# A change to a kernel

A Trainium2 kernel in raw Bass. Each change is traced through the code before it is run; then its result is given, and at the end why.

## The inputs

From the reference program:

~~~python
D_MODEL = 2048
BATCH = 1
SEQ = 512
DEPTH = 2
DEC_BATCH = 8
DEC_SEQ = 1
PAST_LEN = 4096
PAGE_SIZE = 128
HEAD_DIM = 128
H_HG = 4
H_ML = 6
H_RT = 6
W_HG = H_HG * HEAD_DIM
W_ML = H_ML * HEAD_DIM
W_RT = H_RT * HEAD_DIM
D_MIX = W_HG + W_ML + W_RT
CONV_W = 4
HG_CHUNK = 16
CHUNK = 64
ROPE_BASE = 10000.0
EPS = 1e-6
COL_SIZES = (W_HG, W_HG, W_HG,
             W_ML, W_ML, W_ML, H_ML, H_ML,
             W_RT, W_RT, W_RT,
             D_MIX)
N_IN = sum(COL_SIZES)
kernel_name = 'hymba_hgrn2_mlstm_retnet_step'
_drawn_inputs = setup_inputs
def setup_inputs(seed: int = 0) -> dict:
    key = jax.random.key(seed)
    ks = jax.random.split(key, 24)
    def nrm(k, shape, s):
        return s * jax.random.normal(k, shape, dtype=jnp.float32)
    return {
        'x_prompt': nrm(ks[0], (BATCH, SEQ, D_MODEL), 1.0),
        'x_sample': nrm(ks[1], (DEC_BATCH, DEC_SEQ, D_MODEL), 1.0),
        'state_hgrn': nrm(ks[2], (DEPTH, DEC_BATCH, H_HG, HEAD_DIM, HEAD_DIM), 0.5),
        'state_mlstm_C': nrm(ks[3], (DEPTH, DEC_BATCH, H_ML, HEAD_DIM, HEAD_DIM), 0.5),
        'state_mlstm_n': nrm(ks[4], (DEPTH, DEC_BATCH, H_ML, HEAD_DIM), 0.5),
        'state_mlstm_m': nrm(ks[5], (DEPTH, DEC_BATCH, H_ML), 1.0),
        'state_mlstm_conv': nrm(ks[6], (DEPTH, DEC_BATCH, CONV_W - 1, 2 * W_ML), 1.0),
        'state_ret': nrm(ks[7], (DEPTH, DEC_BATCH, H_RT, HEAD_DIM, HEAD_DIM), 0.5),
        'c_prompt': nrm(ks[8], (BATCH, D_MODEL), 1.0),
        'c_sample': nrm(ks[9], (DEC_BATCH, D_MODEL), 1.0),
        'g_norm': 1.0 + nrm(ks[10], (DEPTH, D_MODEL), 0.02),
        'w_ada': nrm(ks[11], (DEPTH, D_MODEL, 3 * D_MODEL), 0.5 * D_MODEL ** -0.5),
        'b_ada': nrm(ks[12], (DEPTH, 3 * D_MODEL), 0.02),
        'w_in': nrm(ks[13], (DEPTH, D_MODEL, N_IN), D_MODEL ** -0.5),
        'hgrn_lb': nrm(ks[14], (DEPTH, W_HG), 1.0),
        'mlstm_conv_w': nrm(ks[15], (DEPTH, CONV_W, 2 * W_ML), CONV_W ** -0.5),
        'mlstm_conv_b': nrm(ks[16], (DEPTH, 2 * W_ML), 0.02),
        'mlstm_b_i': nrm(ks[17], (DEPTH, H_ML), 0.1),
        'mlstm_b_f': jnp.linspace(3.0, 6.0, H_ML, dtype=jnp.float32)[None, :] + nrm(ks[18], (DEPTH, H_ML), 0.1),
        'mlstm_skip': 1.0 + nrm(ks[19], (DEPTH, W_ML), 0.02),
        'w_gn': 1.0 + nrm(ks[20], (DEPTH, D_MIX), 0.02),
        'w_out': nrm(ks[21], (DEPTH, D_MIX, D_MODEL), D_MIX ** -0.5),
        'g_final': 1.0 + nrm(ks[22], (D_MODEL,), 0.02),
    }
def setup_inputs(seed=0):
    import zlib
    import numpy as np
    out = dict(_drawn_inputs(seed))
    spreads = {}
    factors = {'mlstm_skip': 8.0, 'w_gn': 8.0, 'g_final': 2.826}
    for name, (base, spread) in spreads.items():
        noise = np.random.default_rng([zlib.crc32(name.encode()), seed]).standard_normal(out[name].shape)
        drawn = base * np.exp(spread * noise) if base else spread * noise
        out[name] = __import__('jax').numpy.asarray(drawn.astype(out[name].dtype))
    for name, factor in factors.items():
        out[name] = (out[name] * factor).astype(out[name].dtype)
    return out
~~~

## The kernel

This version passes the check below. Parts that the changes do not touch are left out, as marked.

~~~python
from contextlib import ExitStack
import numpy as np
import concourse.bass as bass
from concourse import mybir
F32 = mybir.dt.float32
F32R = mybir.dt.float32r
U8 = mybir.dt.uint8
ALU = mybir.AluOpType
ACT = mybir.ActivationFunctionType
P = 128
DEPTH, D, T, NS, HD = 2, 2048, 512, 8, 128
KB = D // P
TOK = T + NS
HALF = TOK // 2
# ... lines 15 to 17 left out
NH = H_HG + H_ML + H_RT
# ... lines 19 to 24 left out
CONV_W = 4
PAD = CONV_W - 1
# ... lines 27 to 30 left out
ADA_N = 512
ADA_GROUPS = 2 * D // ADA_N
ADA_K = 2
ADA_PIECES = KB // ADA_K
ADA_SLOTS = 5
ADA_PAIRS = ADA_GROUPS * ADA_PIECES // 2
# ... lines 37 to 41 left out
TILES = 4 * NH + KB
# ... lines 43 to 46 left out
N_PRM = R_LB + DEPTH * H_HG
# ... lines 48 to 62 left out
def stores_before(g):
    l, h = divmod(g, NH)
    per_layer = 3 + sum(STORES[k] for k in KINDS)
    return l * per_layer + 1 + sum(STORES[k] for k in KINDS[:h]) + (2 if h > FIRST_ML else 0)
# ... lines 67 to 99 left out
def program(nc, x_prompt, x_sample, st_hg, st_c, st_n, st_m, st_conv, st_rt, c_prompt, c_sample, g_norm,
# ... lines 101 to 103 left out
    with ExitStack() as ctx:
        def sb(name, *shape, dt=F32):
            return ctx.enter_context(nc.sbuf_tensor(name, list(shape), dt))
        def sem(name):
            return ctx.enter_context(nc.semaphore(name))
        pj = ctx.enter_context(nc.psum_tensor("pj", [P, 4, 512], F32))
        mx = ctx.enter_context(nc.psum_tensor("mx", [P, 4, 512], F32))
        cst = sb("cst", P, N_CST)
        lmask = sb("lmask", P, LEVELS * 128, dt=U8)
        with nc.sbuf_tensor("rows", [P, 2 * KB * TOK], F32) as rows_t:
            pass
        hh = sb("hh", P, KB, TOK, dt=F32R)
        hl = sb("hl", P, KB, TOK, dt=F32R)
        o = sb("o", P, KB, TOK)
# ... lines 118 to 120 left out
        whi = sb("whi", P, 2, KB * P, dt=F32R)
        wlo = sb("wlo", P, 2, KB * P, dt=F32R)
        xv = sb("xv", P, 2 * (PAD + TOK) + 3 * TOK)
        x0, x1 = xv[:, 0:PAD + TOK], xv[:, PAD + TOK:2 * (PAD + TOK)]
        v, q, k = (xv[:, 2 * PAD + m * TOK:2 * PAD + (m + 1) * TOK] for m in (2, 3, 4))
        t1, t2, t3, t4 = (sb(n, P, TOK) for n in ("t1", "t2", "t3", "t4"))
# ... lines 127 to 131 left out
        z, zw = sb("z", P, TOK), sb("zw", P, TOK)
        a = t1[:, 0:T].rearrange("p (c t) -> p c t", c=NC)
        kt = t2[:, 0:T].rearrange("p (c t) -> p c t", c=NC)
# ... lines 135 to 142 left out
        levf = lev[:].rearrange("p a b -> p (a b)")
        q_pairs = levf[:, 0:2 * HD]
        rope_t = levf[:, 2 * HD:2 * HD + 2 * TOK]
        iw = levf[:, 2 * HD + 2 * TOK:2 * HD + 2 * TOK + T]
        hc2 = sb("hc", P, 2, N_HC)
        cvr = sb("cvr", NS * PAD, 2, HD)
        cvc = sb("cvc", P, 2, NS * PAD)
        cvo = sb("cvo", PAD + NS, 2, HD)
# ... lines 151 to 160 left out
        gate_a = levf[:, LEVELS * T - 512:LEVELS * T]
        gate_sum = sb("gate_sum", P, 4, P)
# ... lines 163 to 165 left out
        sct = sb("sct", P, KB, 32)
        mod = sb("mod", P, 3 * KB, 9)
        ag = sb("ag", P, KB, 9)
        gw = sb("gw", P, KB, 2 * H_ML)
        gb = sb("gb", P, 2)
        g_i, g_f, g_log, g_b, g_m, g_u, g_src, g_floor, g_diag = (o[0:H_ML, n, :] for n in (15, 14, 13, 12, 11, 9, 8, 7, 6))
        gcol = sb("gcol", P, H_ML, 4, NC)
        gs = sb("gs", P, H_ML, 3)
        gsb = sb("gsb", P, H_ML, NS)
        g8 = sb("g8", H_ML, 12, NS)
        g4 = sb("g4", H_ML, 4, NC)
        m6 = sb("m6", H_ML, NS)
# ... lines 178 to 184 stand in the diff
        ssum = cst[:, C_SUM:C_SUM + 9]
        spare = sem("spare")
        lm_taken, const_in, x_in, prm_in, gates_in = sem("lm_taken"), sem("const_in"), sem("x_in"), sem("prm_in"), sem("gates_in")
        c_in, lm_in = sem("c_in"), sem("lm_in")
        piece_in = [sem(f"piece_in{j}") for j in range(12)]
        piece_used, block_taken, block_tr = sem("piece_used"), sem("block_taken"), sem("block_tr")
        gate_in = [sem(f"gate_in{j}") for j in range(2)]
        gate_used, gate_added, gate_tr, gate_ready = sem("gate_used"), sem("gate_added"), sem("gate_tr"), sem("gate_ready")
        ada_used = sem("ada_used")
        adb_in = [sem(f"adb_in{j}") for j in range(ADA_SLOTS)]
        raw_in = [sem(f"raw_in{j}") for j in range(2)]
        hi_done, lo_done = sem("hi_done"), sem("lo_done")
# ... lines 197 to 202 stand in the diff
        silu_log, silu_sig, silu_exp = sem("silu_log"), sem("silu_sig"), sem("silu_exp")
        sct_made, sct_ready, sct_taken = sem("sct_made"), sem("sct_ready"), sem("sct_taken")
        init_done, lb_diff, lb_ln = sem("init_done"), sem("lb_diff"), sem("lb_ln")
        lb_log, lb_exp = sem("lb_log"), sem("lb_exp")
        prm_tr, prm_taken = sem("prm_tr"), sem("prm_taken")
        ada_taken, ada_sum = sem("ada_taken"), sem("ada_sum")
        ms_ready, rs_made = sem("ms_ready"), sem("rs_made")
        sq_acc, sq_sum = sem("sq_acc"), sem("sq_sum")
        h_hi, hn_ready, h_ready, hs_ready = sem("h_hi"), sem("hn_ready"), sem("h_ready"), sem("hs_ready")
        taken = sem("taken")
        out_added = sem("out_added")
        head_done = sem("head_done")
        ps = {n: sem("p_" + n) for n in ("score", "tr", "u", "o", "back", "cback",
                                         "conv", "bcast", "ostr")}
        vs = {n: sem("v_" + n) for n in ("qk", "a", "chain", "ss", "ho", "blk", "lev", "pred",
                                         "conv_q", "conv_k", "ls", "lsz", "r", "qd", "osc", "nrow", "kw", "d1", "var")}
        as_ = {n: sem("a_" + n) for n in ("vt", "kt", "sr", "l1", "kk", "cvc", "iw",
                                          "cvo", "dt", "lg", "silu", "lgz", "z", "ct", "rs")}
        gsem = {n: sem("g_" + n) for n in ("proj", "a1", "v1", "a2", "tr", "col", "v2")}
        stored, hist_in, rope_in = sem("stored"), sem("hist_in"), sem("rope_in")
        state_in, nrow_in, hc_in = ([sem(f"{n}{j}") for j in range(2)] for n in ("state_in", "nrow_in", "hc_in"))
        fin_n, fin_t, out_st = sem("fin_n"), sem("fin_t"), sem("out_st")
        fin_acc, fin_sum, fin_ms, fin_rs = sem("fin_acc"), sem("fin_sum"), sem("fin_ms"), sem("fin_rs")
        fin_act, fin_dve = sem("fin_act"), sem("fin_dve")
        xrow = rows_t[:, 0:4 * D].rearrange("p (b d) -> p b d", b=4)
        half_h = KB * TOK // 2
# ... lines 229 to 235 left out
        def fin_bank(i):
            return (mx[:, 0], mx[:, 1], pj[:, 0], pj[:, 1], mx[:, 2], pj[:, 2], pj[:, 3])[i % 7]
# ... lines 238 to 242 left out
        def fin_freed(e, i):
            e.wait_ge(fin_dve if i % 2 else fin_act, i // 2 + 1)
        def scorec(l, h, x):
            per = [LEVELS + 1 if k == "hg" else 1 for k in KINDS]
            return l * sum(per) + sum(per[:h]) + x
        def fold(m):
            if m == 0:
                return t3[:, 0:T]
            if m == LEVELS:
                return sm[:, 16:16 + NC]
            return dt[:, T - (T >> (m - 1)):T - (T >> m)]
        def kdec(m):
# ... lines 255 to 264 stand in the diff
            return 3 * (h - FIRST_ML) + x
        def head_of(l, h):
            kind = KINDS[h]
            i = KINDS[:h].count(kind)
            return kind, i, i + l * COUNT[kind], l * NH + h, l * TILES + 4 * h
        def same_parity(g):
            l, h = divmod(g, NH)
            return sum(KINDS[x % NH] == KINDS[h] and x % 2 == g % 2 for x in range(g + 1))
        def o_ready(e, l, kb):
            if kb < LOW_FIRST:
                e.wait_ge(o_lo_first, l * LOW_FIRST + kb + 1)
            else:
                e.wait_ge(o_lo, l * (KB - LOW_FIRST) + kb - LOW_FIRST + 1)
        def high_of(t):
            return whi_third if t % TILES == 2 else whi[:, t % 2, :]
# ... lines 280 to 283 left out
        def _(e):
            def load(t, par, src):
                e.wait_ge(lo_done, t - 1)
                for b in range(2):
                    e.dma_start(raw[:, 2 * par + b, :].rearrange("p (k n) -> p k n", k=KB // 2),
                                src[:, b * KB // 2:(b + 1) * KB // 2, :]).then_inc(raw_in[par], 16)
# ... lines 290 to 307 left out
            def first_piece(p):
                at = piece_at[piece_slot[p]]
# ... lines 310 to 312 left out
                elif piece_slot[p] in (6, 7, 8, 9):
                    e.wait_ge(xt_ready, KB)
                wa = w_ada[0].rearrange("(k p) n -> p k n", p=P)
                if p < KB:
                    src, dst = wa[:, p, 0:D], at
                else:
                    b, k = divmod(p - KB, KB // 2)
                    src = wa[:, 2 * k:2 * k + 2, D + b * D // 2:D + (b + 1) * D // 2]
                    dst = at.rearrange("p (k n) -> p k n", k=2)
# ... lines 322 to 327 left out
            for p in range(FIRST_PIECES):
# ... lines 329 to 331 left out
                if p == 11:
                    e.dma_start(levf[:, 0:LEVELS * 128], lm_d).then_inc(lm_in, 16)
# ... lines 334 to 336 left out
            for l in range(DEPTH):
                wi = w_in[l].rearrange("(k p) n -> p k n", p=P)
                wo = w_out[l].rearrange("(k p) n -> p k n", p=P)
                if l:
                    e.wait_ge(lo_done, l * TILES)
# ... lines 342 to 347 left out
                e.dma_start(conv_s[l, :, 0:PAD - 1, :], st_conv[l, :, 1:PAD, :]).then_inc(stored, 16)
                state = {"hg": (st_hg, hg_s), "ml": (st_c, c_s), "rt": (st_rt, rt_s)}
                def fetch(h):
                    kind, i, n, g, _t = head_of(l, h)
                    e.wait_ge(stored, 16 * stores_before(g - 1 if h else g))
                    e.wait_ge(head_done, g)
# ... lines 354 to 364 left out
                def store(h):
                    kind, i, n, g, _t = head_of(l, h)
                    if h == FIRST_ML:
                        e.dma_start(m_p[l].rearrange("b h -> h b"), g4[:, 3, NC - 1:NC],
                                    allow_slow_non_contiguous=True).then_inc(stored, 16)
                        e.dma_start(m_s[l].rearrange("b h -> h b"), g8[:, 3, :],
                                    allow_slow_non_contiguous=True).then_inc(stored, 16)
                    if kind == "ml":
                        e.wait_ge(as_["cvo"], n + 1)
                        for j in range(2):
                            cs = slice(i * HD + j * W_ML, (i + 1) * HD + j * W_ML)
                            e.dma_start(conv_p[l, 0, :, cs], cvo[0:PAD, j, :]).then_inc(stored, 16)
                            e.dma_start(conv_s[l, :, PAD - 1, cs], cvo[PAD:PAD + NS, j, :]).then_inc(stored, 16)
                    e.wait_ge(vs["ss"], g + 1)
                    e.dma_start(state[kind][1][l, :, i].rearrange("b k v -> k b v"), ss2[:, g % 2]).then_inc(stored, 16)
                    if kind == "ml":
                        e.wait_ge(vs["nrow"], n + 1)
                        for s in range(2):
                            e.dma_start(n_s[l, s::2, i, :], nr2[s:GR:32, g % 2, :]).then_inc(stored, 16)
                        e.dma_start(n_p[l, 0, i:i + 1].rearrange("h d -> d h"), st[:, NC - 1, HD:HD + 1],
                                    allow_slow_non_contiguous=True).then_inc(stored, 16)
                        e.wait_ge(as_["ct"], n + 1)
                        e.dma_start(c_p[l, 0, i], ct[:]).then_inc(stored, 16)
                    else:
                        e.wait_ge(vs["chain"], g + 1)
                        out = hg_p if kind == "hg" else rt_p
                        e.dma_start(out[l, 0, i], st[:, NC - 1, 0:HD]).then_inc(stored, 16)
# ... lines 392 to 397 left out
                for h in range(NH):
                    kind, i, n, g, t = head_of(l, h)
                    cols, slot = COLS[kind], BASE[kind] + i
                    load(t + 2, 0, wi[:, :, i * HD + cols[2]:(i + 1) * HD + cols[2]])
                    load(t + 3, 1, wi[:, :, COL_Z + slot * HD:COL_Z + (slot + 1) * HD])
                    if h == 0:
# ... lines 404 to 406 left out
                        else:
                            e.wait_ge(out_added, l * KB)
                        e.dma_start(y_kept[l], o[:].rearrange("p k t -> p (k t)")).then_inc(y_saved, 16)
                    def gate_load(x):
# ... lines 411 to 413 left out
                        if session == 0:
                            e.wait_ge(prm_taken, 2 * (l + 1))
                            e.wait_ge(head_done, l * NH + FIRST_ML + 1)
                        e.wait_ge(gate_used, l * SESSIONS + session)
                        block, k = divmod(session, 8)
                        for j, at in enumerate((gate_a, gate_b)):
                            e.dma_start(at, w_ada[l].rearrange("(k p) n -> p k n", p=P)
                                        [:, 2 * k + j, 2 * D + 512 * block:2 * D + 512 * (block + 1)]).then_inc(gate_in[j], 16)
                    gate_load(0)
                    if h:
                        store(h - 1)
                    if h + 1 < NH:
                        fetch(h + 1)
                    if h == FIRST_ML:
                        e.wait_ge(head_done, l * NH + FIRST_ML + 1)
                        e.dma_start(rope_t, rope_d).then_inc(rope_in, 16)
                    for j in range(2):
                        if h + 1 < NH:
                            nk, ni = KINDS[h + 1], KINDS[:h + 1].count(KINDS[h + 1])
                            c0 = COLS[nk][j] + ni * HD
                            load(t + 4 + j, j, wi[:, :, c0:c0 + HD])
                        else:
                            load(t + 4 + j, j, wo[:, :, j * P:(j + 1) * P])
# ... lines 437 to 472 stand in the diff
                fin_freed(e, last)
                if b == 4:
                    e.dma_start(y_s.rearrange("b t d -> (b t) d"), ysrow).then_inc(out_st, 16)
                else:
                    e.dma_start(y_p[0, b * P:(b + 1) * P, :], yrow[:, b, :]).then_inc(out_st, 16)
            e.wait_ge(out_st, 80)
            e.wait_ge(stored, 16 * (stores_before(DEPTH * NH) - 1))
        @block.gpsimd
        def _(e):
            def low(t, par):
                e.wait_ge(hi_done, t + 1)
                if t % TILES == 2:
                    e.wait_ge(tile_done, t - 1)
                w = raw[:, 2 * par:2 * par + 2, :].rearrange("p a b -> p (a b)")
                for c in range(LOW_CUT):
                    cs = slice(c * KB * P // LOW_CUT, (c + 1) * KB * P // LOW_CUT)
                    last = e.tensor_tensor(wlo[:, par, cs], w[:, cs], high_of(t)[:, cs].bitcast(F32), ALU.subtract)
                last.then_inc(lo_done, 1)
            def low_o(l, kb):
                e.wait_ge(o_hi, l * KB + kb + 1)
                e.tensor_tensor(hl[:, kb, :], o[:, kb, :], hh[:, kb, :].bitcast(F32), ALU.subtract).then_inc(o_lo, 1)
            for l in range(DEPTH):
# ... lines 495 to 507 left out
        def _(e):
            def quarter(par, part, ready=None, parts=4):
                for kb in range(KB // parts * part, KB // parts * (part + 1)):
                    if ready is not None:
                        ready(kb)
                    for m, (w, x) in enumerate(((whi, hh), (whi, hl), (wlo, hh))):
                        for b in range(2):
                            last = e.matmul(pj[:, 2 * par + b, 0:HALF], w[:, par, kb * P:(kb + 1) * P],
                                            x[:, kb, b * HALF:(b + 1) * HALF],
                                            start=(kb == 0 and m == 0), stop=(kb == KB - 1 and m == 2))
                return last
            def tr(out, src, n):
                return e.transpose(out, src, cst[0:n, C_ID:C_ID + n])
# ... lines 521 to 525 left out
            for kb in range(KB):
                last = tr(mx[:, 2, kb * 9:kb * 9 + 9], crow[:, kb * P:(kb + 1) * P], 9)
            last.then_inc(sct_ready, 1)
            e.wait_ge(x_in, 32)
            for kb in range(KB):
                last = tr(mx[:, 3, kb * NS:(kb + 1) * NS], srow[:, kb * P:(kb + 1) * P], NS)
            last.then_inc(sct_ready, 1)
            for kb in range(KB):
                if kb >= 4:
                    e.wait_ge(xt_taken, kb - 3)
                for b in range(4):
                    last = tr(pj[:, kb % 4, b * P:(b + 1) * P], xrow[:, b, kb * P:(kb + 1) * P], P)
# ... lines 538 to 540 left out
            def norm(n):
# ... lines 542 to 544 left out
                for b in range(2):
                    last = e.matmul(mx[:, (2, 3)[b] if n == 0 else (0, 3)[b], 0:HALF], ones,
                                    zw[:, b * HALF:(b + 1) * HALF], start=True, stop=True)
                last.then_inc(sq_sum, 1)
            for l in range(DEPTH):
                t0 = l * TILES
                def params():
                    e.wait_ge(prm_in, 128)
                    tr(mx[:, 1, 0:N_PRM], prow[0:N_PRM, :], N_PRM)
                    tr(mx[:, 1, 128:128 + N_BIAS], brow[0:N_BIAS, :], N_BIAS).then_inc(prm_tr, 1)
                def params_next():
                    e.wait_ge(prm_in, (l + 2) * 128)
                    tr(mx[:, 3, 0:N_PRM], prow[0:N_PRM, :], N_PRM)
                    tr(mx[:, 3, 128:128 + N_BIAS], brow[0:N_BIAS, :], N_BIAS).then_inc(prm_tr, 1)
                def first_piece(p):
                    e.wait_ge(piece_in[piece_slot[p]], 16 * (loads_of(p) + 1))
                    at = piece_at[piece_slot[p]]
                    if p < KB:
                        w = at.rearrange("p (c j n) -> p j c n", j=4, n=P)
# ... lines 564 to 566 left out
                    else:
# ... lines 568 to 572 left out
                        for x in range(2):
                            w = at.rearrange("p (k c j n) -> p k j c n", k=2, j=4, n=P)[:, x]
# ... lines 575 to 578 left out
                def block_columns(b):
# ... lines 580 to 582 left out
                    for c in range(2 if b else 4):
                        src = z[:, (2 * (b - 1) + c) * P:(2 * (b - 1) + c + 1) * P] if b else zw[:, c * P:(c + 1) * P]
                        at = (2 * (b - 1) + c) * P if b else c * P
                        last = tr(mx[:, 3 if b else 2, at:at + P], src, P)
                    last.then_inc(block_tr, 1)
                def gate_session(h, x):
# ... lines 589 to 591 left out
                    e.wait_ge(head_done, l * NH + h + 1)
                    for i, at in enumerate((gate_a, gate_b)):
                        e.wait_ge(gate_in[i], 16 * (l * SESSIONS + session + 1))
                        for j in range(4):
                            last = e.matmul(mx[32 * j:32 * j + 32, 3, x * P:(x + 1) * P], sct[:, 2 * (session % 8) + i, :],
                                            at[:, j * P:(j + 1) * P], start=(i == 0), stop=(i == 1))
                    last.then_inc(gate_used, 1)
                def ada_columns(n, at, bank, before):
                    e.wait_ge(ada_taken, before + n + 1)
                    for c in range(4):
                        last = e.matmul(mx[:, bank, (4 * n + c) * 9:(4 * n + c) * 9 + 9],
                                        at[n % 2][:, c * P:(c + 1) * P], ssum, start=True, stop=True)
# ... lines 604 to 609 stand in the diff
                        e.wait_ge(adb_in[piece % ADA_SLOTS], 16 * (piece // ADA_SLOTS + 1))
                        for j in range(ADA_K):
                            kb = ADA_K * (piece % ADA_PIECES) + j
                            r = 32 * (kb % 4)
                            last = e.matmul(mx[r:r + 32, n % 2, :], sct[:, kb, :], ada_slot(piece)[:, j, :],
                                            start=(kb < 4), stop=(kb >= KB - 4))
                        last.then_inc(ada_used, 1)
                    if n and pair % 4 == 2:
                        ada_columns(n - 1, (qd, dt), 2, 0)
                if l == 0:
                    for p in range(27):
                        first_piece(p)
# ... lines 622 to 631 left out
                def tile_wait(t, j, g):
                    e.wait_ge(lo_done, t + 1)
                    e.wait_ge(taken, g * 4 + (j + 1))
                def tile(t, j, g, hooks):
                    tile_wait(t + j, j, g)
                    for part in range(8):
                        last = quarter(j % 2, part, parts=8)
                        if part == 7:
                            last.then_inc(tile_done, 1)
                        elif part % 2 and j == 3 and g % NH == NH - 1:
                            last.then_inc(z_quarter, 1)
                        for hook in hooks.get(part, ()):
                            hook()
                def third(t, g):
                    e.wait_ge(hi_done, t + 1)
                    e.wait_ge(taken, g * 4 + 3)
                    for m, (w, x) in enumerate(((whi_third, hh), (whi_third, hl), (wlo[:, 0, :], hh))):
                        if m == 2:
                            e.wait_ge(lo_done, t + 1)
                        for kb in range(KB):
                            for b in range(2):
                                last = e.matmul(pj[:, b, 0:HALF], w[:, kb * P:(kb + 1) * P], x[:, kb, b * HALF:(b + 1) * HALF],
                                                start=(kb == 0 and m == 0), stop=(kb == KB - 1 and m == 2))
                    last.then_inc(tile_done, 1)
                tile_wait(t0, 0, l * NH)
                tile_wait(t0 + 1, 1, l * NH)
# ... lines 658 to 666 left out
                last[0].then_inc(tile_done, 1)
                last[1].then_inc(tile_done, 1)
                def gate_rows_project():
                    e.wait_ge(head_done, l * NH + 2)
                    e.wait_ge(gates_in, (l + 1) * 64)
                    for kb in range(KB):
                        for m, x in enumerate((hh, hl)):
                            for j in range(4):
                                last = e.matmul(mx[32 * j:32 * j + H_ML, 0, 0:HALF], gw[:, kb, (j % 2) * H_ML:(j % 2 + 1) * H_ML],
                                                x[:, kb, (j // 2) * HALF:(j // 2 + 1) * HALF].bitcast(F32),
                                                start=(kb == 0 and m == 0), stop=(kb == KB - 1 and m == 1))
                    last.then_inc(gsem["proj"], 1)
                def gate_columns():
                    e.wait_ge(gsem["v2"], l + 1)
                    e.wait_ge(head_done, l * NH + FIRST_ML)
                    for what, rows in enumerate((g_u, g_src, g_floor)):
                        for c in range(NC):
                            tr(mx[:, 1, (what * NC + c) * 8:(what * NC + c) * 8 + H_ML], rows[:, c * CH:(c + 1) * CH], H_ML)
# ... lines 685 to 688 left out
                    e.matmul(mx[:, 3, 64:64 + H_ML * NS], cst[0:H_ML, C_ONE:C_ONE + 128], g_diag[:, 64:64 + H_ML * NS],
                             start=True, stop=True).then_inc(gsem["tr"], 1)
                bcast = {}
                def hooks_of(h):
                        kind, i, n, g, t = head_of(l, h)
                        ss, hc = ss2[:, g % 2], hc2[:, g % 2]
                        def sample_rows():
                            e.wait_ge(vs["qk"], g + 1)
                            for j, src in enumerate((x1 if kind == "hg" else q, k, v)):
                                s0 = PAD + T if (kind == "hg" and j == 0) else T
# ... lines 699 to 702 left out
                        def v_rows():
                            e.wait_ge(taken, ht(g, 2))
                            for c in range(NC):
                                tr(mx[:, 1, c * HD:(c + 1) * HD], v[:, c * CH:(c + 1) * CH], P)
                        def k_rows():
                            kw = kdec(LEVELS) if kind == "hg" else k
                            for c in range(NC):
                                tr(mx[:, 2, c * HD:(c + 1) * HD], kw[:, c * CH:(c + 1) * CH], P)
                        def rows():
# ... lines 712 to 714 left out
                            else:
                                e.wait_ge(vs["qk"], g + 1)
# ... lines 717 to 721 left out
                            if h + 1 < NH and KINDS[h + 1] == "ml":
                                e.wait_ge(hist_in, 32 * (l * H_ML + h + 2 - FIRST_ML))
                                for j in range(2):
                                    last = tr(mx[:, 3, 384 + 24 * j:384 + 24 * j + 24], cvr[:, j, :], NS * PAD)
                            last.then_inc(ps["tr"], 1)
                        def scores():
                            e.wait_ge(vs["qk"], g + 1)
# ... lines 729 to 736 left out
                        def level_scores(vs_range):
                            def run():
                                for lv in vs_range:
# ... lines 740 to 747 left out
                                    for c in range(NC):
                                        for b in range(1 if lv + 1 == LEVELS else 2):
# ... lines 750 to 752 left out
                                            query = x1[:, PAD + t0_:PAD + t0_ + 64] if lv < 0 else qd[:, t0_:t0_ + 64]
# ... lines 754 to 771 left out
                        def outputs():
# ... lines 773 to 783 left out
                            else:
                                qs = x1[:, PAD + T:PAD + TOK] if kind == "hg" else q[:, T:TOK]
# ... lines 786 to 790 left out
                        def ml_os():
# ... lines 792 to 795 left out
                            tr(mx[:, 3, 128:256], st[:, NC - 1, 0:HD], P).then_inc(ps["cback"], 1)
                        def back():
# ... lines 798 to 800 left out
                            for c in range(NC):
                                tr(mx[:, 2, c * CH:(c + 1) * CH], ho[:, c, :], P)
                            tr(mx[:, 3, 0:GR], hos[0:GR, :], GR).then_inc(ps["back"], 1)
# ... lines 804 to 809 left out
                        def ml_conv():
                            e.wait_ge(taken, ht(g, 1))
                            for j, src in enumerate((x0, x1)):
                                last = tr(mx[0:PAD + NS, 2, j * HD:(j + 1) * HD], src[:, T:T + PAD + NS], P)
# ... lines 814 to 822 left out
                for h in range(NH):
# ... lines 824 to 831 left out
                    if h >= FIRST_ML:
                        for j, part, x in ((0, 7, 0), (1, 3, 1), (1, 7, 2)):
                            own[j][part] = own[j].get(part, ()) + (lambda x=x: gate_session(h, x),)
# ... lines 835 to 842 left out
                def out_part(n, part):
                    if part == 0:
                        e.wait_ge(lo_done, t0 + 4 * NH + n + 1)
                        if n >= 2:
                            e.wait_ge(out_added, l * KB + n - 1)
                        else:
                            e.wait_ge(taken, (l + 1) * NH * 4 + n + 1)
                    last = quarter(n % 2, part, (lambda kb: o_ready(e, l, kb)) if n == 0 else None)
                    if part == 3:
                        last.then_inc(tile_done, 1)
                for n in range(2):
                    for part in range(3):
# ... lines 855 to 873 stand in the diff
            def turned(i):
                b, m = FIN[i]
                e.wait_ge(fin_n, 4 * m + 4)
                if i >= 7:
                    fin_freed(e, i - 7)
                n = NS if b == 4 else P
                for c in range(4):
                    src = o[:, 4 * m + c, T:TOK] if b == 4 else o[:, 4 * m + c, b * P:(b + 1) * P]
                    last = tr(fin_bank(i)[0:n, c * P:(c + 1) * P], src, P)
                last.then_inc(fin_t, 1)
            for i in range(3):
                if i == 2:
                    e.wait_ge(out_added, DEPTH * KB - 1)
# ... lines 887 to 890 left out
            e.matmul(mx[0:NS, 3, 4:5], zw[:, T:TOK], ones[:, 0:1], start=True, stop=True).then_inc(fin_sum, 1)
            e.wait_ge(out_added, DEPTH * KB)
# ... lines 893 to 895 left out
        def _(e):
# ... lines 897 to 901 left out
            c_cols, c_log = t1[:, 0:9 * KB], t2[:, 0:9 * KB]
# ... lines 903 to 911 left out
            act(o[:, :, T:TOK], mx[:, 3, 0:NS * KB].rearrange("p (k s) -> p k s", s=NS), ACT.Copy).then_inc(sct_taken, 1)
            for kb in range(KB):
                e.wait_ge(xt_ready, kb + 1)
                act(o[:, kb, 0:T], pj[:, kb % 4, :], ACT.Copy).then_inc(xt_taken, 1)
            def high(t, half, par, used=True):
                e.wait_ge(raw_in[par], half * 32)
                if used:
                    e.wait_ge(tile_done, t - 1)
                act(high_of(t), raw[:, 2 * par:2 * par + 2, :].rearrange("p a b -> p (a b)"), ACT.Copy).then_inc(hi_done, 1)
            def high_o(l, kb):
                act(hh[:, kb, :], o[:, kb, :], ACT.Copy).then_inc(o_hi, 1)
            def norm(n):
                e.wait_ge(ms_ready, n + 1)
                act(t3[:], t3[:], ACT.Ln)
                e.drain()
                act(t3[:], t3[:], ACT.Exp, scale=-0.5).then_inc(rs_made, 1)
# ... lines 928 to 936 left out
            for l in range(DEPTH):
# ... lines 938 to 949 left out
                def ada_take(n, at, banks, before):
# ... lines 951 to 953 left out
                    act(at[n % 2][:, 0:512], banks[:, n % 2, :], ACT.Copy).then_inc(ada_taken, 1)
                for kb in range(KB):
                    e.wait_ge(hn_ready, l * KB + kb + 1)
                    act(hh[:, kb, 0:T], (t1, t2)[kb % 2][:, 0:T], ACT.Identity, bias=mod[:, kb, 0:1]).then_inc(h_hi, 1)
# ... lines 958 to 968 left out
                def gate_logs():
                    e.wait_ge(gsem["proj"], l + 1)
                    e.wait_ge(y_saved, (l + 1) * 16)
                    for b in range(2):
                        act(g_i[:, b * HALF:(b + 1) * HALF], mx[64 * b:64 * b + H_ML, 0, 0:HALF], ACT.Identity, bias=gb[0:H_ML, 0:1])
                        act(g_f[:, b * HALF:(b + 1) * HALF], mx[64 * b + 32:64 * b + 32 + H_ML, 0, 0:HALF], ACT.Identity,
# ... lines 975 to 989 left out
                def head(h):
                        kind, i, n, g, t0 = head_of(l, h)
                        hc = hc2[:, g % 2]
                        def take(j, dst, off, scale=1.0, swapped=None):
                            t = t0 + j
                            e.wait_ge(tile_done, t + 1)
                            for b in range(2):
                                cs = slice(b * HALF, (b + 1) * HALF)
                                last = act(dst[:, off + b * HALF:off + (b + 1) * HALF], pj[:, 2 * (j % 2) + b, 0:HALF],
                                           ACT.Copy, scale=scale)
                                if swapped is not None:
                                    act(swapped[0:64, cs], pj[64:128, 2 * (j % 2) + b, 0:HALF], ACT.Copy, scale=scale)
                                    last = act(swapped[64:128, cs], pj[0:64, 2 * (j % 2) + b, 0:HALF], ACT.Copy, scale=scale)
# ... lines 1003 to 1005 left out
                        def rows(scaled):
                            e.wait_ge(ps["tr"], g + 1)
# ... lines 1008 to 1029 left out
                        if kind == "rt":
                            take(0, x0, PAD, swapped=t3)
                            take(1, x1, PAD, SCALE, swapped=t4)
# ... lines 1033 to 1035 left out
                        elif kind == "ml":
                            take(0, x0, PAD)
# ... lines 1038 to 1041 left out
                            silu(t3[:], t1[:], "conv_q", 2 * n + 1)
                            take(1, x1, PAD)
                            e.wait_ge(ps["conv"], n + 1)
                            e.wait_ge(stored, 16 * stores_before(g))
                            act(cvo[:], mx[0:PAD + NS, 2, 0:2 * HD].rearrange("p (j d) -> p j d", j=2), ACT.Copy).then_inc(as_["cvo"], 1)
                            silu(t4[:], t2[:], "conv_k", 2 * n + 2)
                            take(2, v, 0)
                            rows("ml")
                        else:
                            take(0, x0, PAD)
                            f = x0[:, PAD:PAD + TOK]
                            e.drain()
                            log1p_exp(t1[:], f).then_inc(as_["l1"], 1)
# ... lines 1055 to 1058 left out
                            act(k[:], t4[:], ACT.Exp, bias=lbc[:, 1, i:i + 1]).then_inc(as_["kk"], 1)
# ... lines 1060 to 1066 left out
                        e.wait_ge(head_done, g + 1)
# ... lines 1068 to 1089 left out
                e.wait_ge(head_done, (l + 1) * NH + 1)
# ... lines 1091 to 1114 left out
        def _(e):
            def tt(out, a_, b_, op):
                return e.tensor_tensor(out, a_, b_, op)
# ... lines 1118 to 1137 left out
            e.sem_inc(head_done, 1)
# ... lines 1139 to 1162 left out
            for l in range(DEPTH):
                bias2 = bc(bia[:, 0:3 * KB], 2, 9)
                prm2 = bc(prm[:, R_NORM:R_NORM + KB], 2, 9)
                if l == 0:
                    e.wait_ge(lm_in, 16)
                    ts(lmask[:], levf[:, 0:LEVELS * 128], 0.5, None, ALU.is_gt).then_inc(lm_taken, 1)
# ... lines 1169 to 1183 left out
                for part in range(2):
                    ks = slice(8 * part, 8 * part + 8)
                    if l == 0:
                        e.wait_ge(block_tr, part + 2)
# ... lines 1188 to 1204 left out
                    for kb in range(8 * part, 8 * part + 9):
                        if kb < 8 * part + 8:
                            stt((t1, t2)[kb % 2][:, 0:T], o[:, kb, 0:T], ag[:, kb, 0:1], t3[:, 0:T], M, M).then_inc(hn_ready, 1)
                        if kb > 8 * part:
                            e.wait_ge(h_hi, l * KB + kb)
                            stt(hl[:, kb - 1, 0:T], (t1, t2)[(kb - 1) % 2][:, 0:T], mod[:, kb - 1, 0:1],
                                hh[:, kb - 1, 0:T].bitcast(F32), A_, S_).then_inc(h_ready, 1)
# ... lines 1212 to 1266 left out
                def gate_copies():
                    e.wait_ge(gsem["tr"], l + 1)
# ... lines 1269 to 1289 left out
                for h in range(NH):
# ... lines 1291 to 1323 left out
                        if kind == "rt":
# ... lines 1325 to 1330 left out
                            e.drain().then_inc(vs["qk"], 1)
# ... lines 1332 to 1336 left out
                        elif kind == "ml":
# ... lines 1338 to 1361 left out
                            e.drain().then_inc(vs["qk"], 1)
                            gate_sums(h)
                            e.wait_ge(ps["score"], scorec(l, h, 1))
                            tt(t1[:, 0:T], mx[:, 0, :], dt[:], M)
                            e.drain().then_inc(vs["a"], 1)
                        else:
                            chunk_decay, token_decay = sm[:, 16:16 + NC], t3[:, T:TOK]
# ... lines 1369 to 1380 left out
                            f = x0[:, PAD:PAD + TOK]
                            stt(t2[:], f, 0.0, t1[:], MIN, S_)
                            e.drain()
                            tt(t4[:], t2[:], f, S_)
                            e.drain().then_inc(vs["d1"], 1)
                            e.wait_ge(as_["kk"], n + 1)
                            ts(t3[:], t3[:], lbv[:, 1, i:i + 1], lbv[:, 0, i:i + 1], M, A_)
# ... lines 1388 to 1397 left out
                            tt(qd[:], x1[:, PAD:PAD + T], t3[:, 0:T], M)
                            e.drain().then_inc(vs["lev"], 1)
                            e.sem_inc(vs["qk"], 1)
                            for lv in range(LEVELS):
# ... lines 1402 to 1404 left out
                                for x in (-1, 0) if lv == 0 else (lv,):
                                    bank = mx[:, (x + 1) % 4, 0:256].rearrange("p (c t) -> p c t", c=NC)
                                    for b in range(1 if x + 1 == LEVELS else 2):
# ... lines 1408 to 1410 left out
                                        elif x + 1 == LEVELS:
# ... lines 1412 to 1425 left out
                        if kind == "ml":
# ... lines 1427 to 1431 left out
                            e.tensor_tensor_reduce(out=t3[0:GR, 0:HD], in0=nr[0:GR], in1=sr[0:GR, 0, :], scale=1.0, scalar=0.0,
# ... lines 1433 to 1440 left out
                        if h + 1 == NH:
                            for kb in range(LOW_FIRST):
                                e.wait_ge(o_hi, l * KB + kb + 1)
                                tt(hl[:, kb, :], o[:, kb, :], hh[:, kb, :].bitcast(F32), S_).then_inc(o_lo_first, 1)
# ... lines 1445 to 1487 left out
                        else:
                            tt(big[0:GR, 0:256].rearrange("p (s d) -> p s d", s=2),
                               mx[0:GR, 3, 256:512].rearrange("p (s d) -> p s d", s=2), bc(pair, 2, HD), M)
# ... lines 1491 to 1528 left out
                            return ap.rearrange("p (j s) -> p j s", s=2)
                        ho_s = mx[:, 3, 0:P].rearrange("p (j x) -> p j x", x=32)[:, :, 0:2]
                        if kind == "ml":
                            e.wait_ge(as_["ct"], n + 1)
                            ts(t2[:], q[:], prm[:, R_SKIP + i:R_SKIP + i + 1], None, M)
                            e.drain()
                            stt(t2[:, 0:T], mx[:, 2, :], gain, t2[:, 0:T], M, A_)
                            stt(by_pair(t2[:, T:TOK]), ho_s, gain, by_pair(t2[:, T:TOK]), M, A_)
                            e.drain()
                            tt(dst, t2[:], z[:], M)
                        else:
                            stt(dst[:, 0:T], mx[:, 2, :], gain, z[:, 0:T], M, M)
# ... lines 1541 to 1551 stand in the diff
                    stt(o[:, n, 0:HALF], p0, gt[:, 0:1], yt[:, 0:HALF], M, A_)
                    stt(o[:, n, HALF:T], p1[:, 0:T - HALF], gt[:, 0:1], yt[:, HALF:T], M, A_)
                    tt(sm[:, 0:NS], p1[:, T - HALF:HALF], gt[:, 1:9], M)
                    e.drain()
                    tt(o[:, n, T:TOK], yt[:, T:TOK], sm[:, 0:NS], A_)
                    e.drain().then_inc(out_added, 1)
                    square(n)
                    if l < DEPTH - 1:
                        if n == KB - 1:
                            e.sem_inc(sq_acc, 1)
                    else:
                        if n == KB - 1:
# ... lines 1564 to 1578 left out
def _states(b):
    return [(DEPTH, b, H_HG, HD, HD), (DEPTH, b, H_ML, HD, HD), (DEPTH, b, H_ML, HD), (DEPTH, b, H_ML),
            (DEPTH, b, PAD, 2 * W_ML), (DEPTH, b, H_RT, HD, HD)]
# ... lines 1582 to 1596 left out
~~~

## The check

Each version is built for the chip and then run in the instruction-level simulator with its race detector on. The run must end, and the outputs must be finite and agree with the reference within bounds. A version can fail by a data race, a semaphore race, a deadlock, NaN or inf, wrong values, a read of memory that it has not written, or a refusal by the build. The simulator fills memory that was never written with NaN and refuses most reads of bytes that still belong to an earlier tile.

## Change 1, to the kernel above

~~~diff
--- before.py
+++ after.py
@@ -178,7 +178,7 @@
         hos = sw
         y_kept = nc.dram_tensor("y_kept", [DEPTH, P, KB * TOK], F32, kind="Internal").ap()
         def y_tile(n):
-            return (t1, t2, t3, t4)[n % 4]
+            return (x0, x1)[n][:, 0:TOK] if n < 2 else (t1, t2, t3, t4)[n % 4][:]
         ident = cst[:, C_ID:C_ID + 128]
         ones = cst[:, C_ONE:C_ONE + 128]
         pair = cst[0:GR, C_PAIR:C_PAIR + 2]
@@ -197,6 +197,7 @@
         tile_done = sem("tile_done")
         y_saved = sem("y_saved")
         y_in = [sem(f"y_in{j}") for j in range(4)]
+        y_first = [sem(f"y_first{j}") for j in range(2)]
         o_hi, o_lo, o_lo_first = sem("o_hi"), sem("o_lo"), sem("o_lo_first")
         z_quarter = sem("z_quarter")
         xt_ready, xt_taken = sem("xt_ready"), sem("xt_taken")
@@ -255,10 +256,11 @@
             return k[:, 0:T] if m == 0 else lev[:, m - 1, :]
         def ada_slot(piece):
             s = piece % ADA_SLOTS
-            at = levf[:, 2 * ADA_N * s:2 * ADA_N * (s + 1)] if s < 3 else xv[:, 2 * ADA_N * (s - 3):2 * ADA_N * (s - 2)]
+            first = 2 * ADA_N * s if s < 3 else (2 * (PAD + TOK) if s == 3 else 0)
+            at = (levf if s < 3 else xv)[:, first:first + 2 * ADA_N]
             return at.rearrange("p (k n) -> p k n", k=ADA_K)
         def ada_quarter(pair):
-            return pair * 9 // 5
+            return 3 + pair * 53 // 31
         def loads_of(piece):
             return piece_slot[:piece].count(piece_slot[piece])
         def session_of(h, x):
@@ -437,36 +439,54 @@
                         if j == 0:
                             gate_load(1)
                             gate_load(2)
-                store(NH - 1)
                 t = l * TILES + 4 * NH
-                e.wait_ge(head_done, (l + 1) * NH + 1)
                 e.wait_ge(y_saved, (l + 1) * 16)
                 def y_load(n):
-                    if n >= 4:
+                    if n < 2:
+                        e.wait_ge(vs["qk"], (l + 1) * NH)
+                    elif n < 6:
+                        e.wait_ge(head_done, (l + 1) * NH + 1)
+                    else:
                         e.wait_ge(out_added, l * KB + n - 3)
-                    e.dma_start(y_tile(n)[:], y_kept[l, :, n * TOK:(n + 1) * TOK]).then_inc(y_in[n % 4], 16)
+                    e.dma_start(y_tile(n), y_kept[l, :, n * TOK:(n + 1) * TOK]).then_inc(y_first[n] if n < 2 else y_in[n % 4], 16)
                 def ada_load(piece):
+                    if piece == 4:
+                        e.wait_ge(out_added, l * KB + 2)
                     if piece >= ADA_SLOTS:
                         e.wait_ge(ada_used, piece - ADA_SLOTS + 1)
                     n, s = divmod(piece, ADA_PIECES)
                     e.dma_start(ada_slot(piece), w_ada[1].rearrange("(k p) n -> p k n", p=P)
                                 [:, ADA_K * s:ADA_K * (s + 1), n * ADA_N:(n + 1) * ADA_N]).then_inc(adb_in[piece % ADA_SLOTS], 16)
-                for n in range(3):
+                def ada_loads(first, quarters):
+                    if l:
+                        return first
+                    upto = min(2 * sum(ada_quarter(p) < quarters for p in range(ADA_PAIRS)) + ADA_SLOTS, 2 * ADA_PAIRS)
+                    for piece in range(first, upto):
+                        ada_load(piece)
+                    return max(first, upto)
+                y_load(0)
+                y_load(1)
+                load(t + 2, 0, wo[:, :, 2 * P:3 * P])
+                store(NH - 1)
+                for n in range(2, 6):
                     y_load(n)
-                loaded = 0
+                if l == 0:
+                    for piece in range(4):
+                        ada_load(piece)
+                loaded = 4
+                load(t + 3, 1, wo[:, :, 3 * P:4 * P])
+                if l == 0:
+                    ada_load(4)
+                    loaded = 5
                 for n in range(2, KB):
-                    load(t + n, n % 2, wo[:, :, n * P:(n + 1) * P])
-                    if n + 1 < KB:
-                        y_load(n + 1)
-                    if n == 5 and l + 1 < DEPTH:
+                    if 6 <= n + 3 < KB:
+                        y_load(n + 3)
+                    loaded = ada_loads(loaded, 4 * n - 5)
+                    if n + 2 < KB:
+                        load(t + n + 2, n % 2, wo[:, :, (n + 2) * P:(n + 3) * P])
+                    if n == 4 and l + 1 < DEPTH:
                         params(l + 1)
-                    if l == 0:
-                        used = 2 * sum(ada_quarter(p) < 4 * n - 6 for p in range(ADA_PAIRS))
-                        for piece in range(loaded, min(used + ADA_SLOTS, 2 * ADA_PAIRS)):
-                            ada_load(piece)
-                            loaded = piece + 1
-                for piece in range(loaded if l == 0 else 2 * ADA_PAIRS, 2 * ADA_PAIRS):
-                    ada_load(piece)
+                    loaded = ada_loads(loaded, 4 * n - 2)
             for b in (0, 4, 1, 2, 3):
                 last = FIN.index((b, 3))
                 fin_freed(e, last - 1)
@@ -604,6 +624,8 @@
                     last.then_inc(ada_sum, 1)
                 def ada_pair(pair):
                     n = pair // 4
+                    if pair == 0:
+                        e.wait_ge(gate_ready, 1)
                     if n >= 2 and pair % 4 == 0:
                         e.wait_ge(ada_taken, n - 1)
                     for piece in (2 * pair, 2 * pair + 1):
@@ -855,19 +877,34 @@
                         out_part(n, part)
                         if (n, part) == (1, 0):
                             late[5][0]()
-                e.wait_ge(head_done, (l + 1) * NH + 1)
-                for c in range(4):
-                    last = tr(mx[:, 3, c * P:(c + 1) * P], gate_sum[:, c, :], P)
-                last.then_inc(gate_tr, 1)
+                            for c in range(4):
+                                last = tr(mx[:, 0, c * P:(c + 1) * P], gate_sum[:, c, :], P)
+                            last.then_inc(gate_tr, 1)
+                def out_pass(m):
+                    if m == 0:
+                        e.wait_ge(hi_done, t0 + 4 * NH + 3)
+                        e.wait_ge(out_added, l * KB + 1)
+                    if m == 2:
+                        e.wait_ge(lo_done, t0 + 4 * NH + 3)
+                    w, x = ((whi, hh), (whi, hl), (wlo, hh))[m]
+                    for kb in range(KB):
+                        for b in range(2):
+                            last = e.matmul(pj[:, b, 0:HALF], w[:, 0, kb * P:(kb + 1) * P], x[:, kb, b * HALF:(b + 1) * HALF],
+                                            start=(kb == 0 and m == 0), stop=(kb == KB - 1 and m == 2))
+                    if m == 2:
+                        last.then_inc(tile_done, 1)
                 for n in range(KB):
-                    for part in range(0 if n > 1 else 3, 4):
-                        out_part(n, part)
+                    for part in range(0 if n > 1 else 3, 3 if n == 2 else 4):
+                        if n == 2:
+                            out_pass(part)
+                        else:
+                            out_part(n, part)
                         if l == 0 and (n, part) == (10, 3):
                             e.wait_ge(gate_ready, 1)
                             params_next()
                         if l == 0:
                             for pair in range(ADA_PAIRS):
-                                if ada_quarter(pair) == (4 * n + part - 6 if n > 1 else n):
+                                if n > 1 and ada_quarter(pair) == 4 * n + part - 6 + (n == 2):
                                     ada_pair(pair)
                 if l == 0:
                     ada_columns(ADA_GROUPS - 1, (qd, dt), 2, 0)
@@ -1541,11 +1578,14 @@
                             stt(by_pair(dst[:, T:TOK]), ho_s, gain, by_pair(z[:, T:TOK]), M, M)
                         e.drain().then_inc(head_done, 1)
                 e.wait_ge(gate_tr, l + 1)
-                tt(mod[:, 2 * KB:3 * KB, :], mx[:, 3, :].rearrange("p (k x) -> p k x", x=32)[:, :, 0:9],
+                tt(mod[:, 2 * KB:3 * KB, :], mx[:, 0, :].rearrange("p (k x) -> p k x", x=32)[:, :, 0:9],
                    bc(bia[:, 2 * KB:3 * KB], 2, 9), A_)
                 e.drain().then_inc(gate_ready, 1)
                 for n in range(KB):
-                    e.wait_ge(y_in[n % 4], (l * (KB // 4) + n // 4 + 1) * 16)
+                    if n < 2:
+                        e.wait_ge(y_first[n], (l + 1) * 16)
+                    else:
+                        e.wait_ge(y_in[n % 4], (l * (KB // 4 - (n % 4 < 2)) + (n + 2) // 4) * 16)
                     e.wait_ge(tile_done, l * TILES + 4 * NH + n + 1)
                     gt, yt = mod[:, 2 * KB + n, :], y_tile(n)
                     p0, p1 = pj[:, 2 * (n % 2), 0:HALF], pj[:, 2 * (n % 2) + 1, 0:HALF]
~~~

### Trace

1. Hunks in order.
 - `y_tile`: tiles 0 and 1 move to `x0`/`x1`; others stay on `t1..t4`, now as APs.
 - Two new semaphores, `y_first`.
 - `ada_slot`: slot 3 at `xv` 1046, slot 4 at `xv` 0. `ada_quarter` is respaced.
 - SP tail: `y_load`, `ada_load`, the wo `load`s, `store(NH-1)` and `params` are reordered, and a `head_done` wait is narrowed.
 - `ada_pair(0)` waits for `gate_ready`.
 - PE: the gate transposes move earlier, bank 3 to bank 0, without the `head_done` wait; `out_pass` handles n=2 as three passes.
 - DVE: gate read from bank 0; new y waits.

2. Sizes: KB=16, TOK=520, HALF=260, PAD=3, NH=16, TILES=80, 8 ada groups, 8 pieces a group, 32 pairs. `xv` is 2606 columns: x0 0..523, x1 523..1046, v 1046..1566, q 1566..2086, k 2086..2606. Slot 3 is 1046..2070, inside v and q. Slot 4 is 0..1024, across x0 and x1. Both are in bounds.

3. Can y tiles 0 and 1 land while the last head still needs x0 or x1? `e.wait_ge(vs["qk"], (l + 1) * NH)` is the last head's count. The hg kind reads x1 after qk (`query = x1[...]`, `qs = x1[...]`), so that head's kind matters. `rope_t` is loaded over `levf` at `h == FIRST_ML`, and hg keeps its levels in `lev`, so hg comes before ml; `hist_in` with `h + 2 - FIRST_ML` makes the ml heads consecutive. The last head is rt. For rt the printed later reads use `q`, `k`, `v`, and qk comes from a drain. Lines 1332 to 1336 are left out. No printed read of x0 or x1 follows qk.

4. Do the pad columns survive? y0 and y1 overwrite x0 and x1 columns 0..2. Old slot 3 (`xv` 0..1024) overwrote both pads in layer 0 as well, so layer 1 cannot have relied on them surviving that phase. The layer-1 y loads into x0 and x1 follow the last head's qk.

5. Slot 4 against y0 and y1: `if piece == 4: e.wait_ge(out_added, l * KB + 2)` is met only after DVE has read both through a drain. Slots 0 to 3 are loaded after `y_load(2..5)`, whose `head_done` wait at 17 covers v, q and `levf`.

6. Reuse of t tiles: y2..y5 are t3, t4, t1, t2, loaded after `head_done`. y6 reuses t3 and waits `out_added` 3, which is n=2 done; y15 reuses t4 after n=11 and waits 12. Both agree.

7. Semaphore values: `y_in[2]` gets n=2,6,10,14 and `y_in[0]` gets n=4,8,12. DVE waits (n+2)//4 of 16: n=2 gives 1, n=4 gives 1, n=6 gives 2, n=13 gives 3, n=15 gives 4. Layer 1 adds 3 for residues 0 and 1, 4 otherwise. `y_first` waits 16 and 32. One load is in flight on each semaphore, because y0 and y1 have `y_first` to themselves and, for n >= 2, y(n+4) is issued after n's `out_added`.

8. Does SP now wait on something only its later instructions give? The head loop issued wo tiles 64 and 65. `load(t + 2, 0, ...)` waits `lo_done` 65, which needs tile 64's high and low parts. Those need `tile_done` 63, whose tiles are already loaded. The last head's progress does not need `store(NH-1)`: its printed `stored` waits count earlier heads. `load(t+3)` waits `lo_done` 66, fed by tile 65. `ada_load(4)` waits `out_added` 2, needing wo tiles 0 and 1, y0, y1 and `gate_tr`, all supplied already.

9. First trip, n=2: no `y_load`; `ada_loads(5, 3)` stays 5. `load(t+4)` waits `lo_done` t+3, tile 66, already loaded. `ada_loads(5, 6)`: quarters are 3, 4, 6, ..., so two pairs count and the bound is 9; piece 8 waits `ada_used` 4, met by pairs 0 and 1 after passes 0 and 1. Trip n=3: `y_load(6)` needs `out_added` 3; bound 11 at 7 needs pair 2, quarter 6, n=3 part 0, with tile 67 loaded; bound 15 at 10 needs pair 4, quarter 9, part 3.

10. Generally, before y(n+3) blocks on tile n-1, all pairs with quarter below 4n-6 have been loaded, exactly those tile n-1 runs. The last trip is bounded by `min(..., 2 * ADA_PAIRS)`: at n=15 the final bound is 58, above the last quarter 3+53=56, so all 64 pieces go out.

11. Does every pair execute once? PE matches 3,4,5 at n=2 (`+ (n == 2)`), 6..9 at n=3, up to 54..57 at n=15. Quarters step by at least one from 3 to 56, so each hits once and in order.

12. ACT's `ada_take` schedule (lines 1091 to 1114) is left out. Group ends move from quarters 5, 12, ..., 55 to 8, 14, ..., 56. Were ACT's positions fixed, a take could precede a high part that PE needs. The helper being shared suggests they follow it, but the printed lines do not settle this.

13. `out_pass`: m=0 waits `hi_done` t0+67, i.e. tile 66, and `out_added` l*KB+1, so pj banks 0 and 1 are free of tile 0. m=1 reads `hl`, waited at n=0 across all kb. m=2 waits `lo_done` t0+67. Start is at m=0 kb=0, stop at m=2 kb=15, one `tile_done`. Low part 66 overwrites `wlo[0]` only after its high part, which waits tile 64's `tile_done`. Interleaved ada matmuls use mx, other banks. Correct sums.

14. Gate transposes: is `gate_sum` complete at `late[5][0]()`? Sessions 3*(h-FIRST_ML)+x reach 32 in the last head, h=15 (FIRST_ML=5). DVE does `gate_sums` early in a head, before the output that the late hook turns. That hook appears to be `back`, whose wait (lines 798 to 800) is left out; it must follow DVE's `ho`, which lies after `gate_sums` in DVE order.

15. Bank 0 at that point: scores were read by DVE before `vs["a"]`, earlier than `ho`. DVE's later reads are `mx[:, 2, :]` and `mx[:, 3, 0:P]`, disjoint from bank 0. The Trainium skill's PSUM page makes two engines on one bank and quadrant a collision, so bank 3 would have been unsafe here; bank 0 is apart. The next writer, `ada_pair(0)`, waits `gate_ready`, set after DVE's drained read. Banks 1 and 2 follow `out_added` 1, after all head reads.

16. `params(l + 1)` at n=4 now follows `out_added` 4 and `lo_done` of tile 69's predecessor; formerly it followed `out_added` 3. It is not earlier in dependency terms. `params_next` on bank 3 keeps its `gate_ready` wait.

17. Operands: y APs are fp32 `[P,520]` slices and legal for DVE; slicing an AP again is fine. The printed semaphores number about 145, below the 256 on the core, of which some are reserved.

18. Weighing: no printed line shows a fault. The riskiest accesses are the early y loads into x0 and x1, closed by the qk wait together with rt being last, and the early bank 0 transposes, closed by the late hook and `gate_ready`. Residual risks, in order: a hidden read of x0 or x1 after qk or a hidden bank 0 access (a race), then ACT's hidden ada order (a hang). The forecast is a pass.

Verdict before the run: it passes the check (chance of passing: 79 in 100).

### Result

The version passed the check. It also gave the right result on a Trainium2 chip.

## Why change 1 passed

A near version failed with a semaphore race:

~~~text
SemaphoreRace: SP (I-645) increments semaphore 141:y_in0 from 16 to 32 and is not ordered after DVE (I-26933)'s wait for it >= 16, which can be met by SP (I-630) (incremented it to 16) and also by this update: on hardware the wait may pass after either.
~~~

From that version to this one:

~~~diff
--- before.py
+++ after.py
@@ -198,4 +198,5 @@
         y_saved = sem("y_saved")
         y_in = [sem(f"y_in{j}") for j in range(4)]
+        y_first = [sem(f"y_first{j}") for j in range(2)]
         o_hi, o_lo, o_lo_first = sem("o_hi"), sem("o_lo"), sem("o_lo_first")
         z_quarter = sem("z_quarter")
@@ -448,5 +449,5 @@
                     else:
                         e.wait_ge(out_added, l * KB + n - 3)
-                    e.dma_start(y_tile(n), y_kept[l, :, n * TOK:(n + 1) * TOK]).then_inc(y_in[n % 4], 16)
+                    e.dma_start(y_tile(n), y_kept[l, :, n * TOK:(n + 1) * TOK]).then_inc(y_first[n] if n < 2 else y_in[n % 4], 16)
                 def ada_load(piece):
                     if piece == 4:
@@ -1582,5 +1583,8 @@
                 e.drain().then_inc(gate_ready, 1)
                 for n in range(KB):
-                    e.wait_ge(y_in[n % 4], (l * (KB // 4) + n // 4 + 1) * 16)
+                    if n < 2:
+                        e.wait_ge(y_first[n], (l + 1) * 16)
+                    else:
+                        e.wait_ge(y_in[n % 4], (l * (KB // 4 - (n % 4 < 2)) + (n + 2) // 4) * 16)
                     e.wait_ge(tile_done, l * TILES + 4 * NH + n + 1)
                     gt, yt = mod[:, 2 * KB + n, :], y_tile(n)
~~~

The easiest place to break was the y semaphores. The change lets SP prefetch y tiles 0 to 5 before DVE has consumed any: `y_load(0)` and `y_load(1)` wait only on `vs["qk"]`, and n=2 to 5 only on `head_done`. With four semaphores indexed `n % 4`, tiles 0 and 4 share `y_in[0]`, and tiles 1 and 5 share `y_in[1]`, with both loads possibly in flight.

The near version did that. Its message says SP's increment of `y_in0` from 16 to 32 is not ordered after DVE's wait for 16, which either increment can meet. The first two increments of `y_in[0]` are the loads of tiles 0 and 4, and the wait for 16 is DVE's wait for tile 0. The DMA page gives the chip's side: two DMAs in flight on one semaphore can fill each other's count before either has landed.

The line that keeps this version right is `.then_inc(y_first[n] if n < 2 else y_in[n % 4], 16)`, with DVE's matching `e.wait_ge(y_first[n], (l + 1) * 16)`. Tiles 2 to 5 then take four separate `y_in` semaphores. From n=6 a load waits `out_added` n-3 within the layer, so tile n-4 has been consumed before its semaphore rises again. The next layer's first loads wait for that layer's last `vs["qk"]`, which DVE gives after all its y waits of the layer before.

The trace in hindsight. The forecast was right. Step 7 decided it: separate `y_first`, and, for n >= 2, y(n+4) issued only after n's `out_added`; its sampled counts recompute correctly.

One clause of step 10 is false: "exactly those tile n-1 runs". `y_load(n+3)` waits for `out_added` n, so tile n-1 is the last needed, running quarters up to 4n-7; but the pairs below 4n-6 also include those of every earlier tile. The clause holds only at n=3, where tile 2's quarters 3 to 5 hold both such pairs (at quarters 3 and 4). Coverage stands.

Steps 3, 12 and 14 rested on left-out lines: reads of x0 or x1 after qk, ACT's ada order, and the hook `late[5][0]`. The pass settles these for the simulator, and the chip result was right.

To carry over. When a change prefetches deeper than the number of completion semaphores, list which loads can be in flight on each one, and check that every reuse is ordered after the consumer's earlier wait or after the increments which that wait counted.
